# A change to a kernel

A Trainium2 kernel in raw Bass. Each change is traced through the code before it is run; then its result is given, and at the end why.

## The inputs

From the reference program:

~~~python
D_MODEL = 1024
BATCH = 1
SEQ = 256
DEPTH = 2
DEC_BATCH = 8
DEC_SEQ = 1
PAST_LEN = 1024
PAGE_SIZE = 128
N_A_LAYERS = DEPTH // 2
N_B_LAYERS = DEPTH - N_A_LAYERS
RET_HEADS = D_MODEL // 256
RET_DK = D_MODEL // RET_HEADS
RET_DV = 2 * RET_DK
RET_CHUNK = 128
ROPE_BASE = 10000.0
FOX_HEADS = D_MODEL // 64
FOX_HD = 64
Q_BLOCK = 128
N_GROUPS = 4
EXPERTS_PER_GROUP = 8
N_EXPERTS = N_GROUPS * EXPERTS_PER_GROUP
TOP_K_INNER = 2
D_EXPERT = D_MODEL // 4
EPS = 1e-6
NEG_INF = -1e30
kernel_name = 'yoco_retnet_fox_hmoe_step'
~~~

The reference program's inputs, by name, type and shape:

~~~text
x_prompt: float32 [1, 256, 1024]
x_sample: float32 [8, 1, 1024]
c_prompt: float32 [1, 1024]
c_sample: float32 [8, 1024]
state_ret: float32 [1, 8, 4, 256, 512]
cache_k: float32 [80, 128, 16, 64]
cache_v: float32 [80, 128, 16, 64]
cache_logf: float32 [80, 128, 16]
page_table: int32 [8, 8]
w_mod: float32 [2, 1024, 6144]
b_mod: float32 [2, 6144]
g_mix: float32 [2, 1024]
g_ffn: float32 [2, 1024]
w_ret_in: float32 [1, 1024, 6144]
w_ret_out: float32 [1, 2048, 1024]
g_kv: float32 [1024]
w_kvmod: float32 [1024, 2048]
b_kvmod: float32 [2048]
w_kv: float32 [1024, 2048]
w_f: float32 [1024, 16]
b_f: float32 [16]
w_fq: float32 [1, 1024, 1024]
w_fo: float32 [1, 1024, 1024]
w_rg: float32 [2, 1024, 4]
w_re: float32 [2, 1024, 32]
w_e_gate: float32 [2, 1024, 8192]
w_e_up: float32 [2, 1024, 8192]
w_e_down: float32 [2, 8192, 1024]
g_final: float32 [1024]
~~~

## The kernel

This version passes the check below. Parts that the changes do not touch are left out, as marked.

~~~python
from contextlib import ExitStack
import numpy as np
import concourse.bass as bass
from concourse import mybir
F32 = mybir.dt.float32
I32 = mybir.dt.int32
BF16 = mybir.dt.bfloat16
ALU = mybir.AluOpType
ACT = mybir.ActivationFunctionType
AX = mybir.AxisListType.X
ds = bass.ds
P = 128
D = 1024
KT = D // P
TP, NS = 256, 8
T = TP + NS
NC = 1 + NS
RH, RK, RV = 4, 256, 512
# ... lines 19 to 24 left out
NE = NG * EG
# ... lines 26 to 32 left out
PAIRS = NE // 2
ROWS = 64
WR = ROWS - NS
XW = 10
FAR = XW // 2
# ... lines 38 to 40 left out
S_KVM = S_MOE0 + 3 * NE
S_FQ = S_KVM + 8
# ... lines 43 to 54 stand in the diff
PAGES = 8
AT_G = {0: 12, 1: 13, 2: 14, 3: 15}
# ... lines 57 to 72 left out
V_BMOD, V_BKV, V_GAIN, V_BF = 0, 96, 112, 160
N_VEC = 161
G_MIX0, G_MIX1, G_FFN0, G_FFN1, G_KV, G_FINAL = range(6)
SH1, SC1, GT1, SH2, SC2, GT2 = range(6)
# ... lines 77 to 79 left out
        self.at = {}
    def add(self, key, bank):
        self.at[key] = (bank, self.count[bank])
        self.count[bank] += 1
L = [0, 1, 2, 3]
X0, X1, X2, M = 4, 5, 6, 7
def plan_turns():
    t = Turns()
    def mods(g, lo=0, hi=None):
        for i in range(lo, MODS[g][1] if hi is None else hi):
            t.add(("row", g, i), (X1, X2)[(MODS[g][2] + i) % 2])
        if lo == 0:
            t.add(("mod", g), M)
# ... lines 93 to 144 left out
    for i in range(8):
# ... lines 146 to 149 left out
            t.add("sam_norm", X2)
        t.add(("g", i, 1), L[(2 * i + 1) % 4])
# ... lines 152 to 183 stand in the diff
            t.add(("sorted", l, k), k)
        for p in range(PAIRS):
# ... lines 186 to 194 left out
            if p:
                for k in range(4, KT):
                    t.add(("sum", l, p - 1, k), k)
            for i in range(2):
                t.add(("Y", l, p, i), L[2 + i])
# ... lines 200 to 208 stand in the diff
        mods("m1b", i, i + 1)
    t.add("flogit", X1)
# ... lines 211 to 233 left out
    for b in range(NS):
        t.add(("pv", b), (X0, M)[b % 2])
        for hh in range(2):
            t.add(("pT", hh, b), L[2 + hh])
# ... lines 238 to 246 stand in the diff
class Steps:
    def __init__(self, eng, sem):
        self.eng, self.sem, self.n, self.offset = eng, sem, 0, None
    def step(self, ins):
        ins.then_inc(self.sem, 1)
        self.n += 1
    def wait(self):
        self.eng.wait_ge(self.sem, self.n if self.offset is None else self.offset + self.n)
# ... lines 255 to 260 left out
def build(nc, consts, x_in, c_in, vecs, wsmall, wstream, kcache, vcache, lfcache, ptable, state,
          y_out, sp_out, ss_out, k_out, vp_out, vs_out, lf_out):
    at = plan_turns()
    ctx = ExitStack()
    with ctx:
        def sb(name, shape, dt=F32):
            return ctx.enter_context(nc.sbuf_tensor(name, shape, dt))
        def sem(name):
            return ctx.enter_context(nc.semaphore(name))
# ... lines 270 to 276 left out
        xn = sb("xn", [P, KT, T])
        h = sb("h", [P, KT, T])
        ring = sb("ring", [P, R, SW])
        mod = [sb(f"mod{l}", [P, 48, NC]) for l in range(2)]
        kvmod = sb("kvmod", [P, 16, NC])
        coef = sb("coef", [P, KT, NC])
        coef2 = sb("coef2", [P, KT, NC])
        root = sb("root", [P, T])
        rstd = sb("rstd", [P, T])
        ms = sb("ms", [P, KT, NS])
# ... lines 287 to 291 left out
        arena = sb("arena", [P, arena_cols])
# ... lines 293 to 337 left out
        me = Region(0)
        act_g = me.take(FF)
        aff = me.take(FF)
        aff_T = me.take(2, P)
# ... lines 342 to 347 stand in the diff
        gates = me.take(2 * TP)
        match = me.take(2 * TP)
        G = me.take(2, T)
        sg = me.take(PAIRS + FAR)
# ... lines 352 to 360 left out
        first, number = rf[:, 2 * NE:3 * NE], rf[:, 3 * NE:4 * NE]
# ... lines 362 to 364 left out
        place_of = me.take(2, TC)
        key_of = me.take(2, TC)
        more = me.take(NE)
        upto_more = me.take(2, 16 + NE)
# ... lines 369 to 374 stand in the diff
        far_val = me.take(3, XW, rows=1)
        fx = Region(0)
        n2 = fx.take(KT, T)
        fq = fx.take(KT, T)
        fk = fx.take(KT, T)
        fo = n2
# ... lines 381 to 424 left out
        x_loaded = sem("x_loaded")
# ... lines 426 to 431 left out
        state_out = [sem(f"state_out{r}") for r in range(SB)]
# ... lines 433 to 445 left out
        pick_ready = sem("pick_ready")
# ... lines 447 to 455 left out
        far_moved = [sem(f"far_moved{l}") for l in range(2)]
        far_steps = [sem(f"far_steps{l}") for l in range(2)]
        past_ready = sem("past_ready")
        cond_ready = sem("cond_ready")
# ... lines 460 to 466 stand in the diff
        dve_steps = sem("dve_steps")
# ... lines 468 to 483 left out
        p_raw = sem("p_raw")
# ... lines 485 to 490 stand in the diff
        ident, ones = c_("ident"), c_("ones")
        gain = [vec[:, V_GAIN + 8 * g:V_GAIN + 8 * g + 8] for g in range(6)]
# ... lines 493 to 504 left out
        def slot(n, rows=KT):
            return home(n)[0].rearrange("p (k c) -> p k c", k=rows)
        def result(eng, key):
            b, n = at[key]
            eng.wait_ge(filled[b], n + 1)
            return bank[b]
        def free(key):
            return drained[at[key][0]]
        def moved(eng, key):
            b, n = at[key]
            eng.wait_ge(drained[b], n + 1)
# ... lines 516 to 519 left out
        def bc(ap, shape):
            return ap.to_broadcast(shape)
        block = ctx.enter_context(nc.Block())
        @block.sync
        def _(sp):
# ... lines 525 to 533 left out
            def stream(lo, hi):
# ... lines 535 to 540 left out
                for n in range(lo + laps * R, hi):
                    sp.wait_ge(slot_used, n - R + 1)
                    sp.dma_start(ring[:, n % R, :], wstream[n]).then_inc(slot_in[n % R], 16)
            for n in range(R, S_RET + 2):
                sp.wait_ge(slot_used, n - R + 1)
                sp.dma_start(ring[:, n % R, :], wstream[n]).then_inc(slot_in[n % R], 16)
            rest_of_constants()
            stream(S_RET + 2, S_MOE1)
            for n in range(S_MOE1, S_MOE1 + RL):
                if n < S_MOE1 + R:
                    sp.wait_ge(slot_used, n - R + 1)
                elif n == S_MOE1 + R:
                    result(sp, ("pv", NS - 1))
                to, arrived, _ = home(n)
                sp.dma_start(to, wstream[n]).then_inc(arrived, 16)
            laps = 3 * NE // RL - 1
            with sp.Fori(0, laps) as lap:
                for n in range(S_MOE1 + RL, S_MOE1 + 2 * RL):
                    sp.wait_ge(slot_used, lap * RL + (n - RL + 1))
                    to, arrived, _ = home(n)
                    sp.dma_start(to, wstream[ds(lap * RL + n, 1)].rearrange("a p n -> p (a n)")).then_inc(arrived, 16)
            for n in range(S_MOE1 + (laps + 1) * RL, SLOTS):
# ... lines 563 to 568 stand in the diff
            pool.wait_ge(ids_in, 16)
# ... lines 570 to 578 left out
            for p in range(NS * RH // 2):
# ... lines 580 to 583 left out
                for u in (2 * p, 2 * p + 1):
                    pool.dma_start(ss_out[state_of(u)], st(u)).then_inc(state_out[u % SB], 16)
                for u in (2 * p, 2 * p + 1):
                    if u + SB < NS * RH:
                        pool.wait_ge(state_out[u % SB], 16 * (u // SB + 1))
                        pool.dma_start(st(u), state[state_of(u + SB)]).then_inc(state_in[u % SB], 16)
            def page_of(j):
                return pool.value_load(page_ids[0:1, ds(j, 1)], min_val=0, max_val=kcache.shape[0] - 1)
            def load_page(cache, r, page_id):
                pool.dma_start(page[:, r, :], cache[ds(page_id, 1)].rearrange("a p n -> p (a n)")) \
# ... lines 594 to 600 stand in the diff
            def far_weights(l):
# ... lines 602 to 643 left out
            for r in range(SB):
                pool.wait_ge(state_out[r], 16 * len(range(r, NS * RH, SB)))
        @block.tensor
        def _(pe):
            first_of_slot = [False]
            def mm(out, w, rhs, start, stop, done=None):
                ins = nc.tensor.matmul(out, w, rhs, start=start, stop=stop, skip_group_check=True)
                if first_of_slot[0]:
                    ins.then_inc(slot_used, 1)
                    first_of_slot[0] = False
                elif done is not None:
                    ins.then_inc(done, 1)
            def take_slot(n):
                _, arrived, count = home(n)
                pe.wait_ge(arrived, count)
                first_of_slot[0] = n > 0
            def begin(key):
                b, n = at[key]
                if n > 0:
                    pe.wait_ge(drained[b], n)
                return bank[b], filled[b]
            def rms(r):
                ps, full = begin(("rms", r))
# ... lines 667 to 676 stand in the diff
            def mod_turn(g, i):
                moved(pe, ("row", g, i))
                if i == 0:
                    mod_ps[g] = begin(("mod", g))
                ps, full = mod_ps[g]
                for m in range(2):
                    ins = nc.tensor.matmul(ps[:, (2 * i + m) * NC:(2 * i + m + 1) * NC],
                                           mrow[:, (MODS[g][2] + i) % 2, m * P:(m + 1) * P],
                                           c_("fold")[:, 0:NC], start=True, stop=True)
# ... lines 686 to 695 stand in the diff
                        mm(ps[rows, 0:256], cs[:, k, :], w[:, k, :], k < MG, k >= KT - MG,
                           full if k == KT - 1 else None)
                    if i:
                        mod_turn(g, i - 1)
                    if i == n - 1:
                        mod_turn(g, i)
# ... lines 702 to 706 left out
            pe.wait_ge(h_ready, 1)
# ... lines 708 to 807 left out
            def head_output(hd):
# ... lines 809 to 812 left out
                sc = at_sb[:, hd % 2, :]
# ... lines 814 to 857 left out
            for n in range(4):
                outs = []
                for half in range(2):
                    j = S_RO + 2 * n + half
                    pe.wait_ge(o_ready, 4 + 4 * half)
                    take_slot(j)
                    w = slot(j)
                    for m in range(2):
                        if half == 0:
                            outs.append(begin(("rout", n, m)))
                        ps, full = outs[m]
                        for k in range(KT):
# ... lines 870 to 888 stand in the diff
                ps, full = begin(("logitsT", l))
# ... lines 890 to 894 left out
                for c in range(TC):
                    for i in range(2):
                        ps, full = begin(("ht", l, c, i))
                        for k in range(4):
# ... lines 899 to 905 stand in the diff
                ps, full = begin(("count", l))
                for c in range(TC):
                    mm(ps[0:NE, 0:P], chosen[:, 2, c, :], ones, c == 0, c == TC - 1, full if c == TC - 1 else None)
                moved(pe, ("count", l))
                ps, full = begin(("place", l))
                for c in range(TC):
                    out = ps[:, c * NE:(c + 1) * NE]
                    for b in range(c):
                        mm(out, ones, chosen[:, 2, b, :], b == 0, False)
# ... lines 915 to 921 stand in the diff
                for c in range(TC):
# ... lines 923 to 943 left out
                def add_rows(p, ks):
                    if ks[0] == 0:
                        moved(pe, ("Y", l, p, 0))
                        moved(pe, ("Y", l, p, 1))
                        pe.wait_ge(match_ready, PAIRS * l + p + 1)
                    for k in ks:
                        ps, full = begin(("sum", l, p, k))
                        mm(ps[:, 0:T], y_sb[:, k * P:(k + 1) * P], G[:, p % 2, :], True, True, full)
                for p in range(PAIRS):
# ... lines 953 to 975 left out
                    for q in range(2):
# ... lines 977 to 980 left out
                        for i in range(2):
                            ps, full = outs[i]
                            for e in range(2):
                                rows = slice(ROWS * e, ROWS * e + ROWS)
# ... lines 985 to 990 stand in the diff
                    with pe.Fori(0, FAR) as i:
                        pe.wait_ge(far_moved[l], i * 5 + 1)
# ... lines 993 to 1001 left out
                        pe.wait_ge(far_moved[l], i * 5 + 2)
# ... lines 1003 to 1005 left out
                        pe.wait_ge(far_moved[l], i * 5 + 3)
# ... lines 1007 to 1014 left out
                        pe.wait_ge(far_moved[l], i * 5 + 4)
# ... lines 1016 to 1033 stand in the diff
            def strip(s):
                return slice(MW * s, MW * s + MW)
# ... lines 1036 to 1167 left out
            pe.wait_ge(o_rows_ready, 1)
            ps, full = begin("oT")
# ... lines 1170 to 1181 stand in the diff
                if scale is None:
                    return nc.scalar.activation(out, in_, ACT.Copy)
                return nc.scalar.activation(out, in_, ACT.Copy, scale=scale)
            act.wait_ge(cond_in, 16)
            act.wait_ge(cond_zero, 1)
            nc.scalar.activation(cs[:, :, 0:NC], coef[:], ACT.Silu).then_inc(cond_ready, 1)
            eps = c_("eps")
            def mods(g, lo=0, hi=None):
# ... lines 1190 to 1206 stand in the diff
                act.wait_ge(state_in[u % SB], 16 * (u // SB + 1))
                copy(st(u), st(u), GAMMA[u // NS]).then_inc(state_scaled, 1)
            def sample_rows(hd):
                ps = result(act, ("os", hd))
                copy(osb, ps[:]).then_inc(free(("os", hd)), 1)
            def head_square(hd):
# ... lines 1213 to 1215 left out
                nc.scalar.activation(squares, oret[:, 4 * hd:4 * hd + 4, 0:TP], ACT.Square).then_inc(o_squared, 1)
# ... lines 1217 to 1223 left out
            for i in range(8):
                for c in range(2):
                    ps = result(act, ("v", i, c))
                    copy(vtok[:, c, i * 256:(i + 1) * 256], ps[:, 0:256]).then_inc(free(("v", i, c)), 1)
# ... lines 1228 to 1253 left out
            for i in range(8):
# ... lines 1255 to 1263 left out
                if i == 5:
                    root_s = norm_s[:, 0, :, :]
                    moved(act, "sam_norm")
                    nc.scalar.activation(root_s, root_s, ACT.Sqrt, bias=eps, scale=1.0 / RV).then_inc(sam_rooted, 1)
# ... lines 1268 to 1282 stand in the diff
                    for i in range(2):
# ... lines 1284 to 1296 stand in the diff
                nc.scalar.activation(r4[:, 4, :, :], r4[:, 0, :, :], ACT.Exp)
                nc.scalar.activation(r1[:, 7, :], r1[:, 6, :], ACT.Exp).then_inc(route_e, 1)
                for k in range(KT):
                    ps = result(act, ("sorted", l, k))
                    copy(x_sorted[:, k, 0:PICKS], ps[:]).then_inc(free(("sorted", l, k)), 1)
                for p in range(PAIRS):
                    ps = result(act, ("GU", l, p))
                    nc.scalar.activation(act_g, ps[:, 0:FF], ACT.Silu).then_inc(silu_ready, 1)
                    if p == 0:
                        ps = result(act, ("spread", l, 1))
                        copy(gates, ps[:]).then_inc(free(("spread", l, 1)), 1)
                    ps = result(act, ("aT", l, p))
# ... lines 1309 to 1322 stand in the diff
                    copy(fq[:, 2 * i + m, :], ps[:, 0:T], HD ** -0.5).then_inc(free(("fq", i, m)), 1)
# ... lines 1324 to 1327 left out
            nc.scalar.activation(fz[:, 3, :], fz[:, 2, :], ACT.Ln, bias=1.0).then_inc(f_exp, 1)
            for i in range(4):
                for m in range(2):
                    ps = result(act, ("fk", i, m))
                    copy(fk[:, 2 * i + m, :], ps[:, 0:T]).then_inc(free(("fk", i, m)), 1)
# ... lines 1333 to 1336 left out
            act.dma_start(k_out, fk).then_inc(stored, 16)
            for i in range(4):
                for c in range(2):
                    ps = result(act, ("fv", i, c))
                    copy(fv[:, c, i * 256:(i + 1) * 256], ps[:, 0:256]).then_inc(free(("fv", i, c)), 1)
# ... lines 1342 to 1346 left out
            nc.scalar.activation(sum3[:, 2:3], most3[:, 2:3], ACT.Exp, bias=sneg).then_inc(past_exp, 1)
            moved(act, ("fv", 3, 0))
            moved(act, ("fv", 3, 1))
            act.dma_start(vp_out, fv).then_inc(stored, 16)
# ... lines 1351 to 1354 left out
            def head_exp(b):
                for hh in range(2):
# ... lines 1357 to 1359 left out
                    nc.scalar.activation(p_sb[:, hh, P:3 * P], s_sb[:, hh, P:3 * P], ACT.Exp,
                                         bias=hneg[:, hh, 1:2], accum_out=hsum[:, hh, 1:2]).then_inc(p_raw, 1)
            ps = result(act, ("pastT", 0))
            copy(pT_past[:, 0:4, :], ps[:].rearrange("p (g n) -> p g n", g=4)).then_inc(free(("pastT", 0)), 1)
            for b in range(NS):
                head_exp(b)
                for hh in range(2):
                    ps = result(act, ("pT", hh, b))
# ... lines 1368 to 1378 stand in the diff
        def _(dve):
            own_steps = Steps(dve, dve_steps)
            step, wait = own_steps.step, own_steps.wait
            tt, stt, tsc = nc.vector.tensor_tensor, nc.vector.scalar_tensor_tensor, nc.vector.tensor_scalar
# ... lines 1383 to 1385 left out
            def add_bias(g, parts):
                ps = result(dve, ("mod", g))
                at_col = 0
                for out, v0 in parts:
                    tiles = out.shape[1]
                    ins = tt(out, ps[:, at_col:at_col + tiles * NC].rearrange("p (t c) -> p t c", c=NC),
                             bc(vec[:, v0:v0 + tiles].unsqueeze(2), [P, tiles, NC]), ALU.add)
                    at_col += tiles * NC
                ins.then_inc(free(("mod", g)), 1)
                moved(dve, ("mod", g))
            def normalise(r):
                moved(dve, ("rms", r))
# ... lines 1398 to 1406 stand in the diff
                    tsc(out[:, k, 0:TP], xn[:, k, 0:TP], cf[:, k, 0:1], sh[:, k, 0:1], ALU.mult, ALU.add)
                wait()
                tt(out[:, :, TP:T], out[:, :, TP:T], sh[:, :, 1:NC], ALU.add).then_inc(h_ready, 1)
# ... lines 1410 to 1412 left out
            dve.wait_ge(h_ready, 1)
# ... lines 1414 to 1509 left out
            def head_scale(hd):
                tiles = slice(4 * hd, 4 * hd + 4)
# ... lines 1512 to 1516 left out
            def gated(i):
                tiles = slice(2 * i, 2 * i + 2)
# ... lines 1519 to 1559 left out
            def residual(name, gate):
                for n in range(4):
                    for m in range(2):
                        t = 2 * n + m
# ... lines 1564 to 1574 stand in the diff
                wait()
                step(tt(is_max, v, bc(best[0].unsqueeze(2), [P, 3, n]), ALU.is_equal))
# ... lines 1577 to 1580 left out
                wait()
# ... lines 1582 to 1588 stand in the diff
                    dve.wait_ge(sp_stored, 16 * RH)
                else:
                    dve.wait_ge(stored, 32)
                    dve.wait_ge(lf_stored, 16)
                step(nc.vector.memset(lg, 0.0))
# ... lines 1594 to 1602 stand in the diff
                moved(dve, ("logitsT", l))
# ... lines 1604 to 1725 left out
                gate = mod[l][:, 8 * GT2:8 * GT2 + 8, :]
                def add_rows(p):
                    for k in range(KT):
                        ps = result(dve, ("sum", l, p, k))
                        step(tt(ms[:, k, :], ps[:, TP:T], gate[:, k, 1:NC], ALU.mult))
                        stt(x[:, k, 0:TP], ps[:, 0:TP], gate[:, k, 0:1], x[:, k, 0:TP], ALU.mult, ALU.add) \
# ... lines 1732 to 1737 stand in the diff
                for p in range(2):
                    take_windows(p)
                for p in range(PAIRS):
                    ps = result(dve, ("GU", l, p))
                    dve.wait_ge(silu_ready, PAIRS * l + p + 1)
# ... lines 1743 to 1745 left out
                    if p == 0:
# ... lines 1747 to 1749 left out
                        nc.vector.tensor_copy(sg[:, 0:PAIRS], ps[:, 0:PAIRS]).then_inc(free(("sample_gates", l)), 1)
# ... lines 1751 to 1753 left out
                    else:
                        add_rows(p - 1)
# ... lines 1756 to 1765 stand in the diff
                        for e in range(2):
# ... lines 1767 to 1771 left out
                        tt(aff, bank[0][:, FF:2 * FF], act_g, ALU.mult).then_inc(far_moved[l], 1)
                        dve.wait_ge(far_product[l], i * 5 + 3)
                        nc.vector.tensor_copy(aff_T, bank[1][:, 0:2 * P].rearrange("p (m n) -> p m n", m=2)) \
                            .then_inc(far_moved[l], 1)
# ... lines 1776 to 1778 left out
                        ins.then_inc(far_moved[l], 1)
# ... lines 1780 to 1785 left out
                        tt(x[:, :, TP:T], x[:, :, TP:T], ms[:], ALU.add).then_inc(far_moved[l], 1)
# ... lines 1787 to 1802 stand in the diff
            step(nc.vector.memset(qa, 0.0))
            moved(dve, ("fq", 3, 0))
            moved(dve, ("fq", 3, 1))
# ... lines 1806 to 1819 left out
            tsc(fz[:, 0, :], ps[0:FH, 0:T], vec[0:FH, V_BF:V_BF + 1], None, ALU.add).then_inc(free("flogit"), 1)
            moved(dve, "flogit")
            stt(fz[:, 1, :], fz[:, 0, :], -1.0, fz[:, 0, :], ALU.mult, ALU.min).then_inc(f_neg, 1)
            dve.wait_ge(f_exp, 2)
            stt(fz[:, 1, :], fz[:, 0, :], 0.0, fz[:, 3, :], ALU.min, ALU.subtract).then_inc(logf_ready, 1)
# ... lines 1825 to 1938 left out
            residual("fout", mod[1][:, 8 * GT1:8 * GT1 + 8, :])
            dve.wait_ge(stored, 32)
# ... lines 1941 to 1949 stand in the diff
        a, n = CONST[name]
# ... lines 1951 to 1984 left out
    pair = np.arange(PAIRS + FAR)
    put("rowkey", np.where(row[:, None] < WR, WR * (2 * pair[None, :] + i[:, None] // ROWS) + row[:, None], -1))
    put("mask", row[:, None] == WR + np.arange(NS)[None, :])
    for half in range(2):
# ... lines 1989 to 1998 left out
def column_slots(w):
    return w.reshape(KT, P, -1, 256).transpose(2, 1, 0, 3).reshape(-1, P, SW)
def weight_stream(w_mod, w_kvmod, w_ret_in, w_ret_out, w_kv, w_fq, w_fo, w_gate, w_up, w_down):
    s = np.empty((SLOTS, P, SW), np.float32)
    m0, m1, kvm = column_slots(w_mod[0]), column_slots(w_mod[1]), column_slots(w_kvmod)
    s[S_M0A:S_M0A + 8] = m0[0:8]
    s[S_M0B:S_M0B + 4] = m0[8:12]
    s[S_RET:S_RET + 24] = column_slots(w_ret_in)
    s[S_M0C:S_M0C + 8] = m0[12:20]
    s[S_RO:S_RO + 8] = w_ret_out.reshape(2, KT, P, 4, 256).transpose(3, 0, 2, 1, 4).reshape(8, P, SW)
# ... lines 2009 to 2018 stand in the diff
        m[:, 0:4] = gu.transpose(3, 0, 2, 1, 4, 5, 6).reshape(PAIRS, 4, P, SW)
        m[:, 4:6] = w_down[l].reshape(PAIRS, 2, 2, P, D).transpose(0, 2, 3, 1, 4).reshape(PAIRS, 2, P, SW)
    return s
def kernel(x_prompt, x_sample, c_prompt, c_sample, state_ret, cache_k, cache_v, cache_logf, page_table,
# ... lines 2023 to 2038 left out
    ins = {
        "consts": constants(),
        "x_in": features(np.concatenate([a["x_prompt"][0], a["x_sample"][:, 0]])),
        "c_in": features(np.concatenate([a["c_prompt"], a["c_sample"]])),
        "vecs": vectors,
        "wsmall": np.concatenate(small, 1),
# ... lines 2045 to 2072 left out
    sp = r["sp_out"].transpose(0, 2, 1, 3).reshape(1, 1, RH, RK, RV)
    ss = r["ss_out"].transpose(0, 2, 1, 3).reshape(1, NS, RH, RK, RV)
    return (y[None, :TP], y[TP:, None], sp, ss, k[None, :TP], vp, lf[None, :TP], k[TP:, None], vs, lf[TP:, None])
~~~

## The check

Each version is built for the chip and then run in the instruction-level simulator with its race detector on. The run must end, and the outputs must be finite and agree with the reference within bounds. A version can fail by a data race, a semaphore race, a deadlock, NaN or inf, wrong values, a read of memory that it has not written, or a refusal by the build. The simulator fills memory that was never written with NaN and refuses most reads of bytes that still belong to an earlier tile.

## Change 1, to the kernel above

~~~diff
--- before.py
+++ after.py
@@ -43,12 +43,17 @@
 S_M1B = S_FQ + 1
 S_KV = S_FQ + 8
 S_FO = S_KV + 8
-S_M1C = S_FO + 4
-S_M1D = S_M1C + 8
+S_M1C = S_FO + 1
+S_M1D = S_FO + 12
 S_MOE1 = S_M1D + 4
 SLOTS = S_MOE1 + 3 * NE
 MODS = {"m0a": (S_M0A, 8, 0, 1), "m0b": (S_M0B, 4, 8, 1), "m0c": (S_M0C, 8, 12, 1), "m0d": (S_M0D, 12, 20, 1),
         "kvm": (S_KVM, 8, 32, 1), "m1b": (S_M1B, 4, 40, 2), "m1c": (S_M1C, 8, 44, 1), "m1d": (S_M1D, 4, 52, 1)}
+def mod_slot(g, i):
+    first, _, _, apart = MODS[g]
+    if g == "m1c":
+        return first + (3 * (i // 2) + i % 2 if i < 4 else i + 3)
+    return first + apart * i
 SB = 8
 AT_V = {3: 0, 4: 1, 5: 2, 6: 3, 7: 4}
 AT_HEAD = {0: (5, 6), 1: (7, 8), 2: (9, 10), 3: (11,)}
@@ -152,32 +157,28 @@
         if i in AT_G:
             rows(AT_G[i])
     mods("m0c")
+    t.add(("rms", 1), X0)
     for n in range(4):
         for m in range(2):
             t.add(("rout", n, m), L[(2 * n + m) % 4])
     def moe(l):
         if l == 0:
-            mods("m0d", 0, 2)
+            mods("m0d", 0, 5)
         else:
-            mods("m1c", 0, 3)
-        t.add(("rms", 1 + 2 * l), X0)
-        if l == 0:
-            mods("m0d", 2, 8)
-        else:
-            mods("m1c", 3)
+            mods("m1c", 4)
         t.add(("logits", l), X1)
         t.add(("logitsT", l), X1)
         for c in range(TC):
             for i in range(2):
                 t.add(("ht", l, c, i), L[2 * c + i])
         if l == 0:
-            mods("m0d", 8, 10)
+            mods("m0d", 5, 9)
         else:
             mods("m1d", 0, 2)
         t.add(("count", l), X2)
         t.add(("place", l), X0)
         if l == 0:
-            mods("m0d", 10)
+            mods("m0d", 9)
         else:
             mods("m1d", 2)
         for k in range(KT):
@@ -200,9 +201,8 @@
         for k in range(KT):
             t.add(("sum", l, PAIRS - 1, k), 4 + k % 4)
     moe(0)
-    mods("kvm", 0, 2)
     t.add(("rms", 2), X0)
-    mods("kvm", 2)
+    mods("kvm")
     for i in range(4):
         for m in range(2):
             t.add(("fq", i, m), L[(2 * i + m) % 4])
@@ -238,9 +238,12 @@
         t.add(("po", b), L[0])
         if b + 1 < NS:
             head_scores(b + 1)
+    t.add(("rms", 3), X0)
     for n in range(4):
         for m in range(2):
             t.add(("fout", n, m), L[(2 * n + m) % 4])
+        if n < 2:
+            mods("m1c", 2 * n, 2 * n + 2)
     moe(1)
     t.add(("rms", 4), X0)
     return t.at
@@ -342,6 +345,7 @@
         xw = me.take(2, KT, 2 * ROWS)
         x_sorted = me.take(KT, PICKS + WR)
         y_sb = me.take(D)
+        sq_at = me.at
         h_tok = me.take(TC, D)
         pick = me.take(TC, PICKS)
         keys = me.take(2 * TP)
@@ -369,6 +373,7 @@
         before_more = me.take(NE)
         far_base = me.take(NE)
         count_T = me.take(P, rows=NE)
+        sq_last = arena[:, sq_at:sq_at + KT * T].rearrange("p (k n) -> p k n", k=KT)
         sample_w = me.take(2, NE, rows=NS)
         far_of = me.take(2, XW, NE, rows=1)
         far_part = me.take(3, XW * NE, rows=1).rearrange("p r (j e) -> p r j e", j=XW)
@@ -460,7 +465,11 @@
         cond_zero = sem("cond_zero")
         squared = sem("squared")
         h_ready = sem("h_ready")
-        x_ready = sem("x_ready")
+        x_pair = sem("x_pair")
+        sq_pair = sem("sq_pair")
+        xn_tile = sem("xn_tile")
+        h_tile = sem("h_tile")
+        far_squared = [sem(f"far_squared{l}") for l in range(2)]
         o_squared = sem("o_squared")
         o_rooted = sem("o_rooted")
         o_ready = sem("o_ready")
@@ -485,6 +494,7 @@
         p_ready = sem("p_ready")
         sp_stored = sem("sp_stored")
         stored = sem("stored")
+        y_stored = sem("y_stored")
         def c_(name, rows=P):
             a, n = CONST[name]
             return cst[0:rows, a:a + n]
@@ -563,6 +573,10 @@
                 sp.wait_ge(slot_used, n - RL + 1)
                 to, arrived, _ = home(n)
                 sp.dma_start(to, wstream[n]).then_inc(arrived, 16)
+            for i in range(KT // 2):
+                sp.wait_ge(h_tile, 3 * KT + 2 * i + 2)
+                sp.dma_start(y_out[:, 2 * i:2 * i + 2, :], h[:, 2 * i:2 * i + 2, :]).then_inc(y_stored, 16)
+            sp.wait_ge(y_stored, 16 * (KT // 2))
         @block.gpsimd
         def _(pool):
             pool.dma_start(page_ids[:], ptable).then_inc(ids_in, 16)
@@ -594,7 +608,7 @@
                     .then_inc(page_in[r], 16)
             for r in range(SB):
                 pool.wait_ge(state_out[r], 16 * len(range(r, NS * RH, SB)))
-            pool.wait_ge(x_ready, 1)
+            pool.wait_ge(pick_ready, 1)
             pool.wait_ge(sp_stored, 16 * RH)
             for r in range(PAGES):
                 load_page(kcache, r, page_of(r))
@@ -667,10 +681,20 @@
                 pe.wait_ge(squared, r + 1)
                 for k in range(KT):
                     mm(ps[:, 0:T], ones, xn[:, k, :], k == 0, k == KT - 1, full if k == KT - 1 else None)
-            def columns(key, n, m, src):
+            rms_ps = {}
+            def rms_pair(r, i, sq):
+                if i == 0:
+                    rms_ps[r] = begin(("rms", r))
+                ps, full = rms_ps[r]
+                pe.wait_ge(sq_pair, 4 * (r - 1) + i + 1)
+                for k in (2 * i, 2 * i + 1):
+                    mm(ps[:, 0:T], ones, sq[:, k, :], k == 0, k == KT - 1, full if k == KT - 1 else None)
+            def columns(key, n, m, src, tiles=None):
                 w = slot(n)
                 ps, full = begin(key)
                 for k in range(KT):
+                    if tiles is not None:
+                        pe.wait_ge(h_tile, tiles + k + 1)
                     mm(ps[:, 0:T], w[:, k, m * P:(m + 1) * P], src[:, k, :], k == 0, k == KT - 1,
                        full if k == KT - 1 else None)
             mod_ps = {}
@@ -686,10 +710,10 @@
                 if i == MODS[g][1] - 1:
                     ins.then_inc(full, 1)
             def mods(g, lo=0, hi=None):
-                first, n, _, apart = MODS[g]
+                n = MODS[g][1]
                 for i in range(lo, n if hi is None else hi):
-                    take_slot(first + apart * i)
-                    w = slot(first + apart * i)
+                    take_slot(mod_slot(g, i))
+                    w = slot(mod_slot(g, i))
                     ps, full = begin(("row", g, i))
                     for k in range(KT):
                         rows = slice(k % MG * MW, k % MG * MW + MW)
@@ -870,19 +894,21 @@
                             mm(ps[:, 0:T], w[:, k, m * P:(m + 1) * P], oret[:, half * KT + k, :],
                                half == 0 and k == 0, half == 1 and k == KT - 1,
                                full if half == 1 and k == KT - 1 else None)
+                    if half == 0 and n:
+                        rms_pair(1, n - 1, xn)
             def moe(l, base):
                 if l == 0:
                     mods("m0d", 0, 2)
                 else:
-                    mods("m1c", 0, 3)
-                rms(1 + 2 * l)
+                    mods("m1c", 4, 6)
+                rms_pair(1 + 2 * l, 3, xn)
                 if l == 0:
-                    mods("m0d", 2, 8)
+                    mods("m0d", 2, 5)
                 else:
-                    mods("m1c", 3)
-                pe.wait_ge(h_ready, 2 + 3 * l)
+                    mods("m1c", 6)
                 ps, full = begin(("logits", l))
                 for k in range(KT):
+                    pe.wait_ge(h_tile, 2 * KT * l + k + 1)
                     mm(ps[0:36, 0:T], w_r[l][:, k, :], h[:, k, :], k == 0, k == KT - 1,
                        full if k == KT - 1 else None)
                 moved(pe, ("logits", l))
@@ -899,7 +925,7 @@
                             ins = nc.tensor.transpose(ps[:, k * P:(k + 1) * P], h[:, 4 * i + k, c * P:(c + 1) * P], ident)
                         ins.then_inc(full, 1)
                 if l == 0:
-                    mods("m0d", 8, 10)
+                    mods("m0d", 5, 9)
                 else:
                     mods("m1d", 0, 2)
                 pe.wait_ge(chosen_ready, l + 1)
@@ -915,7 +941,7 @@
                     mm(out, c_("upto")[:, 0:P], chosen[:, 2, c, :], c == 0, True)
                 mm(ps[:, 2 * NE:4 * NE], count_T, c_("before", NE), True, True, full)
                 if l == 0:
-                    mods("m0d", 10)
+                    mods("m0d", 9)
                 else:
                     mods("m1d", 2)
                 pe.wait_ge(pick_ready, l + 1)
@@ -985,6 +1011,8 @@
                                 mm(ps[rows, :], aff_T[:, q, rows], w[:, e, i * 512:(i + 1) * 512], q == 0, q == 1,
                                    full if q * e else None)
                 add_rows(PAIRS - 1, range(KT))
+                for i in range(3):
+                    rms_pair(2 + 2 * l, i, sq_last)
                 with pe.If(further(pe, l) > 0):
                     for k in range(4, KT):
                         moved(pe, ("sum", l, PAIRS - 1, k))
@@ -1016,18 +1044,19 @@
                         for k in range(KT):
                             mm(bank[k][:, 0:T], y_sb[:, k * P:(k + 1) * P], G[:, 0, :], True, True,
                                far_product[l] if k == KT - 1 else None)
-                    pe.wait_ge(far_moved[l], 5 * FAR)
+                    pe.wait_ge(far_squared[l], 1)
+                    for k in range(6):
+                        mm(rms_ps[2 + 2 * l][0][:, 0:T], ones, sq_last[:, k, :], k == 0, False)
             moe(0, S_MOE0)
             mods("kvm", 0, 2)
-            rms(2)
+            rms_pair(2, 3, sq_last)
             mods("kvm", 2)
-            pe.wait_ge(h_ready, 3)
             for i in range(4):
                 take_slot(S_FQ + 2 * i)
                 for m in range(2):
-                    columns(("fq", i, m), S_FQ + 2 * i, m, h)
+                    columns(("fq", i, m), S_FQ + 2 * i, m, h, KT if i + m == 0 else None)
                 mods("m1b", i, i + 1)
-            pe.wait_ge(h_ready, 4)
+            pe.wait_ge(h_ready, 2)
             ps, full = begin("flogit")
             for k in range(KT):
                 mm(ps[0:FH, 0:T], w_f[:, k, :], n2[:, k, :], k == 0, k == KT - 1, full if k == KT - 1 else None)
@@ -1170,12 +1199,17 @@
             mm(ps[:, 0:P], o_rows.rearrange("p u d -> p (u d)"), ident, True, True, full)
             moved(pe, "oT")
             moved(pe, ("po", NS - 1))
+            fo_at = (0, 3, 6, 7)
             for n in range(4):
-                take_slot(S_FO + n)
+                take_slot(S_FO + fo_at[n])
                 for m in range(2):
-                    columns(("fout", n, m), S_FO + n, m, fo)
+                    columns(("fout", n, m), S_FO + fo_at[n], m, fo)
+                    if n and m == 0:
+                        rms_pair(3, n - 1, xn)
+                if n < 2:
+                    mods("m1c", 2 * n, 2 * n + 2)
             moe(1, S_MOE1)
-            rms(4)
+            rms_pair(4, 3, sq_last)
         @block.scalar
         def _(act):
             def copy(out, in_, scale=None):
@@ -1190,17 +1224,23 @@
                 for i in range(lo, MODS[g][1] if hi is None else hi):
                     ps = result(act, ("row", g, i))
                     copy(mrow[:, (MODS[g][2] + i) % 2, :], ps[:, 0:256]).then_inc(free(("row", g, i)), 1)
-            def rms(r):
-                if r == 0:
-                    act.wait_ge(x_loaded, 16)
-                else:
-                    act.wait_ge(x_ready, r)
-                nc.scalar.activation(xn[:], x[:], ACT.Square).then_inc(squared, 1)
+            def square_pair(r, i, sq):
+                act.wait_ge(x_pair, 4 * (r - 1) + i + 1)
+                pair = slice(2 * i, 2 * i + 2)
+                nc.scalar.activation(sq[:, pair, :], x[:, pair, :], ACT.Square).then_inc(sq_pair, 1)
+            def rms_root(r):
                 ps = result(act, ("rms", r))
                 nc.scalar.activation(root[:], ps[:, 0:T], ACT.Sqrt, bias=eps, scale=1.0 / D) \
                     .then_inc(free(("rms", r)), 1)
+            def prompt_tiles(r, cf, sh):
+                for k in range(KT):
+                    act.wait_ge(xn_tile, KT * (r - 1) + k + 1)
+                    nc.scalar.activation(h[:, k, 0:TP], xn[:, k, 0:TP], ACT.Identity, bias=sh[:, k, 0:1],
+                                         scale=cf[:, k, 0:1]).then_inc(h_tile, 1)
             act.wait_ge(consts_in, 32)
-            rms(0)
+            act.wait_ge(x_loaded, 16)
+            nc.scalar.activation(xn[:], x[:], ACT.Square).then_inc(squared, 1)
+            rms_root(0)
             mods("m0a")
             mods("m0b")
             def scale_state(u):
@@ -1268,15 +1308,23 @@
             mods("m0c")
             def moe(l):
                 if l == 0:
+                    act.wait_ge(state_out[SB - 1], 16 * len(range(SB - 1, NS * RH, SB)))
+                    for i in range(3):
+                        square_pair(1, i, xn)
                     mods("m0d", 0, 2)
-                    act.wait_ge(state_out[SB - 1], 16 * len(range(SB - 1, NS * RH, SB)))
                 else:
-                    mods("m1c", 0, 3)
-                rms(1 + 2 * l)
+                    square_pair(3, 0, xn)
+                    mods("m1c", 2, 4)
+                    square_pair(3, 1, xn)
+                    square_pair(3, 2, xn)
+                    mods("m1c", 4, 6)
+                square_pair(1 + 2 * l, 3, xn)
+                rms_root(1 + 2 * l)
                 if l == 0:
-                    mods("m0d", 2, 8)
+                    mods("m0d", 2, 5)
                 else:
-                    mods("m1c", 3)
+                    mods("m1c", 6)
+                prompt_tiles(1 + 2 * l, coef, mod[l][:, 8 * SH2:8 * SH2 + 8, :])
                 ps = result(act, ("logits", l))
                 copy(lgT, ps[0:36, 0:T]).then_inc(free(("logits", l)), 1)
                 for c in range(TC):
@@ -1284,13 +1332,13 @@
                         ps = result(act, ("ht", l, c, i))
                         copy(h_tok[:, c, i * 512:(i + 1) * 512], ps[:]).then_inc(free(("ht", l, c, i)), 1)
                 if l == 0:
-                    mods("m0d", 8, 10)
+                    mods("m0d", 5, 9)
                 else:
                     mods("m1d", 0, 2)
                 ps = result(act, ("count", l))
                 copy(count_T, ps[0:NE, 0:P]).then_inc(free(("count", l)), 1)
                 if l == 0:
-                    mods("m0d", 10)
+                    mods("m0d", 9)
                 else:
                     mods("m1d", 2)
                 act.wait_ge(route_x, l + 1)
@@ -1309,14 +1357,21 @@
                     copy(aff_T, ps[:, 0:2 * P].rearrange("p (m n) -> p m n", m=2)).then_inc(free(("aT", l, p)), 1)
                     ps = result(act, ("Y", l, p, 0))
                     copy(y_sb[:, 0:512], ps[:]).then_inc(free(("Y", l, p, 0)), 1)
+                for i in range(3):
+                    square_pair(2 + 2 * l, i, sq_last)
                 with act.If(further(act, l) > 0):
                     with act.Fori(0, FAR) as i:
                         act.wait_ge(far_product[l], i * 5 + 2)
                         nc.scalar.activation(act_g, bank[0][:, 0:FF], ACT.Silu).then_inc(far_silu[l], 1)
+                    act.wait_ge(far_moved[l], 5 * FAR)
+                    nc.scalar.activation(sq_last[:, 0:6, :], x[:, 0:6, :], ACT.Square).then_inc(far_squared[l], 1)
             moe(0)
+            square_pair(2, 3, sq_last)
             mods("kvm", 0, 2)
-            rms(2)
-            mods("kvm", 2)
+            rms_root(2)
+            mods("kvm", 2, 5)
+            prompt_tiles(2, coef2, mod[1][:, 8 * SH1:8 * SH1 + 8, :])
+            mods("kvm", 5)
             for i in range(4):
                 for m in range(2):
                     ps = result(act, ("fq", i, m))
@@ -1368,11 +1423,14 @@
                     copy(pT_sb[:, hh, :], ps[:, 0:3 * P]).then_inc(free(("pT", hh, b)), 1)
                 ps = result(act, ("po", b))
                 copy(fo[:, b, 0:TP], ps[:, 0:TP]).then_inc(free(("po", b)), 1)
+            mods("m1c", 0, 2)
             moe(1)
-            rms(4)
-            act.wait_ge(h_ready, 6)
-            act.dma_start(y_out, h[:]).then_inc(stored, 16)
-            act.wait_ge(stored, 16 * 3)
+            square_pair(4, 3, sq_last)
+            rms_root(4)
+            for k in range(KT):
+                act.wait_ge(xn_tile, 3 * KT + k + 1)
+                copy(h[:, k, :], xn[:, k, :], gain[G_FINAL][:, k:k + 1]).then_inc(h_tile, 1)
+            act.wait_ge(stored, 16 * 2)
             act.wait_ge(lf_stored, 16)
             act.wait_ge(vs_stored, 16)
         @block.vector
@@ -1398,9 +1456,23 @@
                 step(nc.vector.reciprocal(rstd[:], root[:]))
                 wait()
                 step(tt(xn[:], x[:], bc(rstd[:].unsqueeze(1), [P, KT, T]), ALU.mult))
+            def scaling(cf, g, table, scale):
+                step(stt(cf[:], table[:, 8 * scale:8 * scale + 8, :], 1.0, bc(gain[g].unsqueeze(2), [P, KT, NC]),
+                         ALU.add, ALU.mult))
+            def normalise_tiles(r, cf, sh):
+                moved(dve, ("rms", r))
+                step(nc.vector.reciprocal(rstd[:], root[:]))
+                wait()
+                step(tt(xn[:, :, TP:T], x[:, :, TP:T], bc(rstd[:, TP:T].unsqueeze(1), [P, KT, NS]), ALU.mult))
+                wait()
+                step(tt(h[:, :, TP:T], xn[:, :, TP:T], cf[:, :, 1:NC], ALU.mult))
+                wait()
+                step(tt(h[:, :, TP:T], h[:, :, TP:T], sh[:, :, 1:NC], ALU.add))
+                for k in range(KT):
+                    tt(xn[:, k, 0:TP], x[:, k, 0:TP], rstd[:, 0:TP], ALU.mult).then_inc(xn_tile, 1)
             def modulate(out, cf, g, table, shift, scale):
-                sh, sc = table[:, 8 * shift:8 * shift + 8, :], table[:, 8 * scale:8 * scale + 8, :]
-                step(stt(cf[:], sc, 1.0, bc(gain[g].unsqueeze(2), [P, KT, NC]), ALU.add, ALU.mult))
+                sh = table[:, 8 * shift:8 * shift + 8, :]
+                scaling(cf, g, table, scale)
                 wait()
                 step(tt(out[:, :, TP:T], xn[:, :, TP:T], cf[:, :, 1:NC], ALU.mult))
                 for k in range(KT):
@@ -1564,11 +1636,13 @@
                         ps = result(dve, (name, n, m))
                         stt(x[:, t, 0:TP], ps[:, 0:TP], gate[:, t, 0:1], x[:, t, 0:TP], ALU.mult, ALU.add)
                         tt(ms[:, t, :], ps[:, TP:T], gate[:, t, 1:NC], ALU.mult).then_inc(free((name, n, m)), 1)
-                moved(dve, (name, 3, 0))
-                moved(dve, (name, 3, 1))
-                tt(x[:, :, TP:T], x[:, :, TP:T], ms[:], ALU.add).then_inc(x_ready, 1)
+                    moved(dve, (name, n, 0))
+                    moved(dve, (name, n, 1))
+                    pair = slice(2 * n, 2 * n + 2)
+                    tt(x[:, pair, TP:T], x[:, pair, TP:T], ms[:, pair, :], ALU.add).then_inc(x_pair, 1)
+            add_bias("m0c", [(mod[0][:, 24:40, :], V_BMOD + 24)])
+            scaling(coef, G_FFN0, mod[0], SC2)
             residual("rout", mod[0][:, 8 * GT1:8 * GT1 + 8, :])
-            add_bias("m0c", [(mod[0][:, 24:40, :], V_BMOD + 24)])
             def first_max(v, most, is_max, weight, first, best):
                 n = v.shape[2]
                 step(nc.vector.tensor_reduce(best[0], v, AX, ALU.max))
@@ -1582,7 +1656,10 @@
                 step(tt(most, weight, bc(best[1].unsqueeze(2), [P, 3, n]), ALU.is_equal))
                 wait()
             def moe(l):
-                normalise(1 + 2 * l)
+                if l == 1:
+                    add_bias("m1c", [(mod[1][:, 24:40, :], V_BMOD + 72)])
+                    scaling(coef, G_FFN1, mod[1], SC2)
+                normalise_tiles(1 + 2 * l, coef, mod[l][:, 8 * SH2:8 * SH2 + 8, :])
                 if l == 0:
                     for r in range(SB):
                         dve.wait_ge(state_out[r], 16 * len(range(r, NS * RH, SB)))
@@ -1594,9 +1671,6 @@
                 step(nc.vector.memset(x_sorted[:, :, PICKS:], 0.0))
                 step(nc.vector.memset(upto_more[:, :, 0:16], 0.0))
                 step(nc.vector.memset(sg[:, PAIRS:], 0.0))
-                if l == 1:
-                    add_bias("m1c", [(mod[1][:, 24:40, :], V_BMOD + 72)])
-                modulate(h, coef, G_FFN0 + l, mod[l], SH2, SC2)
                 ps = result(dve, ("logitsT", l))
                 nc.vector.tensor_copy(lg[:, 0:2, :], ps[:, 0:72].rearrange("p (c n) -> p c n", c=2))
                 nc.vector.tensor_copy(lg[0:NS, 2, :], ps[0:NS, 72:108]).then_inc(free(("logitsT", l)), 1)
@@ -1732,6 +1806,20 @@
                             .then_inc(free(("sum", l, p, k)), 1)
                     wait()
                     step(tt(x[:, :, TP:T], x[:, :, TP:T], ms[:], ALU.add))
+                def add_last_rows(p):
+                    for k in range(KT):
+                        ps = result(dve, ("sum", l, p, k))
+                        step(tt(ms[:, k, :], ps[:, TP:T], gate[:, k, 1:NC], ALU.mult))
+                        stt(x[:, k, 0:TP], ps[:, 0:TP], gate[:, k, 0:1], x[:, k, 0:TP], ALU.mult, ALU.add) \
+                            .then_inc(free(("sum", l, p, k)), 1)
+                        if k % 2:
+                            pair = slice(k - 1, k + 1)
+                            wait()
+                            ins = tt(x[:, pair, TP:T], x[:, pair, TP:T], ms[:, pair, :], ALU.add)
+                            if k < KT - 1:
+                                ins.then_inc(x_pair, 1)
+                            else:
+                                step(ins)
                 wait()
                 for k in range(KT):
                     moved(dve, ("sorted", l, k))
@@ -1756,10 +1844,11 @@
                     match_rows(p % 2, c_("rowkey")[:, p:p + 1], sg[:, p:p + 1], own_steps, match_ready)
                     ps = result(dve, ("Y", l, p, 1))
                     nc.vector.tensor_copy(y_sb[:, 512:D], ps[:]).then_inc(free(("Y", l, p, 1)), 1)
-                add_rows(PAIRS - 1)
+                add_last_rows(PAIRS - 1)
                 with dve.If(further(dve, l) > 0):
                     for k in range(4, KT):
                         moved(dve, ("sum", l, PAIRS - 1, k))
+                    dve.wait_ge(sq_pair, 4 * (1 + 2 * l) + 3)
                     far_own = Steps(dve, far_steps[l])
                     with dve.Fori(0, FAR) as i:
                         far_own.enter(i, 2 + KT + 1)
@@ -1787,16 +1876,17 @@
                         far_own.leave(FAR)
                     dve.wait_ge(far_moved[l], 5 * FAR)
                 wait()
-                tsc(ms[:, 0, 0:1], ms[:, 0, 0:1], 0.0, None, ALU.mult).then_inc(x_ready, 1)
+                tsc(ms[:, 0, 0:1], ms[:, 0, 0:1], 0.0, None, ALU.mult).then_inc(x_pair, 1)
             moe(0)
-            normalise(2)
+            scaling(coef2, G_MIX1, mod[1], SC1)
+            normalise_tiles(2, coef2, mod[1][:, 8 * SH1:8 * SH1 + 8, :])
             step(nc.vector.memset(n2s, 0.0))
             step(nc.vector.memset(lf_rep, 0.0))
             step(nc.vector.tensor_copy(only_bf, c_("negeye")))
-            modulate(h, coef2, G_MIX1, mod[1], SH1, SC1)
             add_bias("kvm", [(kvmod[:], V_BKV)])
+            dve.wait_ge(xn_tile, 2 * KT)
             modulate(n2, coef, G_KV, kvmod, 0, 1)
-            dve.wait_ge(h_ready, 4)
+            dve.wait_ge(h_ready, 2)
             nc.vector.tensor_copy(n2s[:, :, 0:NS], n2[:, :, TP:T]).then_inc(n2s_ready, 1)
             half = [slice(64 * r, 64 * r + 64) for r in range(2)]
             step(nc.vector.memset(qz_cols, 0.0))
@@ -1941,9 +2031,11 @@
             dve.wait_ge(vs_stored, 16)
             dve.wait_ge(lf_stored, 16)
             moe(1)
-            normalise(4)
+            moved(dve, ("rms", 4))
+            step(nc.vector.reciprocal(rstd[:], root[:]))
             wait()
-            tt(h[:], xn[:], bc(gain[G_FINAL].unsqueeze(2), [P, KT, T]), ALU.mult).then_inc(h_ready, 1)
+            for k in range(KT):
+                tt(xn[:, k, :], x[:, k, :], rstd[:], ALU.mult).then_inc(xn_tile, 1)
 def constants():
     c = np.zeros((P, N_CONST), np.float32)
     def put(name, value):
@@ -2009,10 +2101,10 @@
     s[S_M0D:S_M0D + 12] = np.concatenate([m0[20:24], m1[0:8]])
     s[S_KVM:S_KVM + 8] = kvm
     s[S_FQ:S_FQ + 8] = np.stack([column_slots(w_fq), m1[8:12]], 1).reshape(8, P, SW)
-    s[S_M1C:S_M1C + 8] = m1[12:20]
+    s[[mod_slot("m1c", i) for i in range(8)]] = m1[12:20]
     s[S_M1D:S_M1D + 4] = m1[20:24]
     s[S_KV:S_KV + 8] = column_slots(w_kv)
-    s[S_FO:S_FO + 4] = column_slots(w_fo)
+    s[[S_FO, S_FO + 3, S_FO + 6, S_FO + 7]] = column_slots(w_fo)
     for l, base in ((0, S_MOE0), (1, S_MOE1)):
         m = s[base:base + 3 * NE].reshape(PAIRS, 6, P, SW)
         gu = np.stack([w[l].reshape(4, 2, P, PAIRS, 2, FF) for w in (w_gate, w_up)], 5)
~~~

### Trace

1. Hunks in order.
 - Slot map: `S_M1C = S_FO + 1`, `S_M1D = S_FO + 12`, new `mod_slot`.
 - Plan: rms 1 and 3 on X0 before rout/fout; m0d split 0-5, 5-9, 9-12; m1c 0-2 and 2-4 among the fouts; kvm whole.
 - `sq_last`: an arena view starting where `h_tok` starts.
 - Semaphores: `x_ready` out; `x_pair`, `sq_pair`, `xn_tile`, `h_tile`, `far_squared`, `y_stored` in.
 - SP stores y by pairs. Pool waits `pick_ready` before pages.
 - PE: `rms_pair`, per-tile `h_tile` waits, a far redo of the rms sums.
 - ACT: `square_pair`, `rms_root`, `prompt_tiles`, far squares, final gain copies.
 - DVE: `scaling`, `normalise_tiles`, per-pair residual, `add_last_rows`.
 - Host weight stream reordered.

2. Weight slots. `mod_slot("m1c", i)` gives offsets from S_FO of 1, 2, 4, 5 for i=0..3 and 8, 9, 10, 11 for i=4..7. `fo_at` takes 0, 3, 6, 7. The twelve are disjoint; m1d follows at 12-15, and S_MOE1 stays S_FO+16. PE takes FO0, m1c 0-1, FO3, m1c 2-3, FO6, FO7, m1c 4-7: ascending. `slot_used` is incremented by the first `mm` after `take_slot`, and among the fouts `rms_pair` comes only after `columns` has consumed that flag. The k=0 matmul has no `done`, so no `full` is lost. The host fills the same indices. Closed.

3. Bank turns. Only order within a bank matters. m0d rows alternate X1 (even i), X2 (odd i). PE runs 0-1, rms pair, 2-4, logits on X1, then 5-8, count on X2, then 9-11: the plan's order. m1c 0-3 precede 4-7, then logits. The `("mod","m1c")` turn on M follows the pv turns on M and is begun by `mod_turn(g, 0)`. For kvm, the plan places rms 2 before the rows and PE interleaves it, but X0 is separate from X1, X2 and M. rms 3 on X0 follows pv in both. Closed.

4. Pair counters. `x_pair`: rout gives 1-4; `add_last_rows` gives 5, 6, 7 (its k=7 add is a `step`), and the closing `tsc` 8; fout 9-12; second moe 13-16. `square_pair(r, i)` waits 4(r-1)+i+1: (1,0) 1, (2,3) 8, (3,0) 9, (4,3) 16. `sq_pair` follows the same numbering; DVE's far wait `4 * (1 + 2 * l) + 3` is 7 or 15, the first three pairs. `h_tile`: logits wait 1-8 and 17-24, fq 9-16, SP 26, 28, 30, 32. `h_ready` is now incremented only by the first modulation and n2, matching the waits on 1 and 2. Each counter has one incrementing engine. Closed.

5. Does the rout interleave cycle? At n=1, half 0, PE waits `sq_pair` 1. ACT needs `x_pair` 1, which DVE gives after rout 0, already filled. DVE first runs `add_bias("m0c")`; the plan and ACT's `mods("m0c")` put those turns before rout, though the PE call is in omitted lines. ACT also waits `state_out[SB - 1]` first. The state pipeline's waits are omitted too; nothing printed makes them depend on rout. For fout: PE's m1c rows 0-1 need ACT's `mods("m1c", 0, 2)`, which precedes `square_pair(3, 0)`; rows 2-3 need ACT past square (3,0), which needs only fout 0. DVE's `add_bias("m1c")` comes after the residual, and ACT drains rows 4-7 without DVE beyond `x_pair` 12. No cycle.

6. Act in `prompt_tiles`. It waits on `xn_tile`, from DVE after `moved(dve, ("rms", r))`, which `rms_root` released earlier. In r=2 PE may stall on kvm rows past 4 meanwhile, but DVE needs no PE there. `add_bias("kvm")` comes after the tiles. Closed.

7. Are the sample columns of h visible to PE? DVE's last `step(tt(h[:, :, TP:T]...` has no wait before the xn tiles. PE waits only `h_tile`, reached through ACT's wait on `xn_tile`. The Trainium skill's PSUM page says VectorE queues are strict FIFO, and its tensor page lists ACT/DVE as strict FIFO. An xn tile's completion increment comes from a later DVE instruction, so the chain needs completion order on one engine. Its VectorE page adds that the next op, unless it is not held, does not start until the pipe empties, but warns that this is no visibility fence for a same-engine read after write. Here the reader is another engine, behind two further semaphore hops. The `modulate` tail, unchanged, leans on the same thing: its last `tsc` calls are uncounted, and `h_ready` comes from the later `tt`. Same-engine reads (rstd, xn sample columns, h) do have `wait()`. The risk is small.

8. xn and coef. Squares in xn are read by PE before `full`, then root, then `moved`, so DVE's overwrite follows. The n2 `modulate` reads xn after `dve.wait_ge(xn_tile, 2 * KT)`. `scaling(coef...)` is a counted step, waited after the reciprocal before any `xn_tile`, so ACT sees it. `coef` is rewritten for kv after ACT's r=1 reads, ordered through logits. The r=2 pass uses `coef2`. mod[0] columns 24:40 (SH2, SC2) are disjoint from the rout gate 16:24. Closed.

9. `sq_last` lifetime. It is 8·264 = 2112 columns: `h_tok` is TC·D = 2048, plus 64 of `pick`. ACT writes it after copying Y of the last pair, so the PE sort that reads h_tok and pick is done (ACT copied every `sorted` bank). Could far rounds still read h_tok? x_sorted holds a full bank, 512 columns, and 256 prompt tokens with two picks make 512, so every pick is already sorted there. The far gather's own lines are omitted; the printed far lines name y_sb, G, aff, aff_T, act_g and banks among others, and y_sb lies before `sq_at`. `qz_cols` and `qa` overwrite the area only after rms 2 is drained. Closed as far as printed.

10. Far branch. PE's first three rms pairs sit in X0; the far loop writes `bank[k]` for k=0..7, X0 included. Afterwards `mm(rms_ps[2 + 2 * l][0][:, 0:T], ones, sq_last[:, k, :], k == 0, False)` starts afresh, and pair 3 adds k=6, 7. ACT recomputes tiles 0-5 after `far_moved` 5·FAR; PE's old reads precede the `far_product` that ACT waited on. DVE waits `sq_pair` before changing x. Pair 3 is squared after the closing `tsc`, so it has the final x. Untaken, all three blocks skip alike. Closed.

11. `add_last_rows`: ms is a step, `wait()` precedes the pair's sample add, and the stt on x is earlier in the queue. The final `wait()` covers the k=7 add before `tsc`. Closed.

12. Operands. `ACT.Identity` takes [P,1] bias and scale; the ScalarE page allows pointer operands for both. Final `copy` passes a [P,1] scale; the Trainium skill does not say Copy refuses it. All in SBUF, fp32.

13. h writes before the state waits. `normalise_tiles` now writes h ahead of DVE's `state_out` loop. Where `st(u)` lives is omitted; ACT's guard of slot 7 alone before xn shows one slot there, and h was the retention projections' input. Nothing printed puts a slot in h.

14. Output. SP stores h pairs after `h_tile`; ACT's final `stored` target falls to 32, matching k_out and vp_out. Pool's `pick_ready` is later than the old `x_ready`, and moe(0) reaches it without pages.

15. No fault follows from the printed lines. The riskiest access is the reuse of X0 and `sq_last` around the far branch, closed by the `k == 0` restart after `far_squared`. Residual doubt lies in omitted lines: state slots, far gather and the Copy scale. The forecast is a pass.

Verdict before the run: it passes the check (chance of passing: 81 in 100).

### Result

The version failed with a data race.

~~~text
RaceCondition: Single-core race (core 0)
WRITE(arena) without proper synchronization with prior op WRITE(arena) which is DVE instruction #271, but this WRITE is only synchronized with DVE instructions through #270.
Prior Instruction I-9027 : DVE Memset wait:S[sp_stored]>=64 out=[dt.float32@arena_set+13541:[[25600, 128], [1, 108]]] mode=Const constant=0  update:S[dve_steps]++1
Current Instruction I-9032 : DVE TensorCopy wait:S[filled5]>=23 out=[dt.float32@arena_set+13541:[[25600, 128], [1, 72]]] in=[dt.float32@bank5_set:[[512, 128], [1, 72]]] 
~~~

## Trying a fix

Both writes are DVE's, to the same arena columns from 13541. The prior one, #271, is `step(nc.vector.memset(lg, 0.0))`, counted on `dve_steps`; its wait `sp_stored>=64` places it in `moe(0)`. The current one copies `logitsT` into `lg[:, 0:2, :]` behind `filled5>=23`. That result descends from `h_tile` and ACT's `xn_tile` waits, so it very likely vouches for DVE only through #270, the last xn tile; queue order proves nothing about the memset. Before, `modulate` stood between them, and its `wait()` covered the memsets. Removing `modulate(h, coef, G_FFN0 + l, mod[l], SH2, SC2)` removed that wait. A repair can wait on `dve_steps` after the memsets and before the copies. One wait there serves both copies and both layers. After `normalise_tiles(2, ...)`, the n2 `modulate` still supplies one.

~~~diff
--- before.py
+++ after.py
@@ -1672,4 +1672,5 @@
                 step(nc.vector.memset(upto_more[:, :, 0:16], 0.0))
                 step(nc.vector.memset(sg[:, PAIRS:], 0.0))
+                wait()
                 ps = result(dve, ("logitsT", l))
                 nc.vector.tensor_copy(lg[:, 0:2, :], ps[:, 0:72].rearrange("p (c n) -> p c n", c=2))
~~~

`wait()` asks for every counted DVE step so far, the memset of `lg` and those after it included, so both copies follow them. It adds no increment and changes no count; the memsets depend on nothing after the wait, so no cycle appears. What remains is a fault hidden behind this one: the `sq_last` reuse, the far branch, or the final Copy with a per-partition scale. The first two were traced closed as far as printed, and nothing was found against the third, so a pass is likelier. Chance of passing: 80 in 100.

The patched version passed the check.

The run confirms that one `wait()` before the copies clears the race and that the version then passes; it was not run on a chip. The patch cures the fault for the check: the copies now follow the completed memsets. The wait also covers the three later memsets, which these copies do not need; nothing of the change is undone.

## Why change 1 failed

The deciding rule is the one that the message applies: queue order alone does not order two overlapping DVE writes. The Trainium skill's VectorE page denies that the DRAIN makes a same-engine read after write safe, but reports that one intervening DVE op removes the stale read. Three memsets intervene here; for a write after write, harmlessness is inference.

On a chip. Only the checker objects to this; by the code and the pages no harm to the result on a chip follows (not run).

The trace in hindsight. No step visited the removal of `modulate(h, coef, G_FFN0 + l, mod[l], SH2, SC2)` in `moe`. Step 1 lists DVE's additions only, and the later steps never list the wait that left with that call. Step 8 traced `coef` and `xn` but not the `lg` memset; step 13 looked at that stretch only for state slots.

Step 7 came near: "Same-engine reads (rstd, xn sample columns, h) do have `wait()`". It checked reads in `normalise_tiles` and no same-engine overwrite after it. Step 15's "No fault follows from the printed lines" was therefore wrong.

The printed lines show it all, though the `lg` memset stands just above the hunk, and the patched version adds nothing but the missing wait.

To carry over. When a change removes or moves up a call that contains a completion wait, find the accesses it was covering and check that each later access that conflicts with one of them is still ordered after it, by a wait or an explicit drain of its own or by a chain through other engines; such a chain covers an engine only through the instruction whose increment starts it.
